# A change to a kernel

A Trainium2 kernel in Tile. Each change is traced through the code before it is run; then its result is given, and at the end why.

## The inputs

From the reference program:

~~~python
D_MODEL = 1024
BATCH = 1
SEQ = 1024
DEPTH = 2
SSD_HEAD_DIM = 64
SSD_WIDTH = D_MODEL
SSD_HEADS = SSD_WIDTH // SSD_HEAD_DIM
SSD_GROUPS = 4
SSD_STATE = 128
SSD_CONV = 4
SSD_CHUNK = 128
SSD_CONV_CH = SSD_WIDTH + 2 * SSD_GROUPS * SSD_STATE
DA_QK_DIM = 64
DA_V_DIM = 128
DA_HEADS = D_MODEL // DA_V_DIM
DA_QK_WIDTH = DA_HEADS * 2 * DA_QK_DIM
DA_WIDTH = DA_HEADS * DA_V_DIM
Q_BLOCK = 128
REL_BUCKETS = 32
REL_MAX_DIST = 128
EVEN_SPLITS = (SSD_WIDTH, SSD_CONV_CH, SSD_HEADS, DA_QK_WIDTH, DA_QK_WIDTH, DA_WIDTH, DA_WIDTH)
EVEN_IN = sum(EVEN_SPLITS)
EVEN_MIX = SSD_WIDTH + DA_WIDTH
HG_HEAD_DIM = 128
HG_WIDTH = 2 * D_MODEL
HG_HEADS = HG_WIDTH // HG_HEAD_DIM
HG_CHUNK = 16
ODD_IN = 4 * HG_WIDTH
N_EVEN = (DEPTH + 1) // 2
N_ODD = DEPTH // 2
EPS = 1e-6
kernel_name = "ssd_diffattn_hgrn2_hybrid"
_first_inputs = setup_inputs
_narrow_inputs = setup_inputs
~~~

The reference program's inputs, by name, type and shape:

~~~text
x: float32 [1, 1024, 1024]
norm_w: float32 [2, 1024]
final_norm_w: float32 [1024]
rel_bias: float32 [32, 8]
even_w_in: float32 [1, 1024, 7184]
even_w_out: float32 [1, 2048, 1024]
conv_w: float32 [1, 4, 2048]
conv_b: float32 [1, 2048]
dt_bias: float32 [1, 16]
A_log: float32 [1, 16]
D_skip: float32 [1, 16]
ssd_norm_w: float32 [1, 1024]
lambda_q1: float32 [1, 64]
lambda_k1: float32 [1, 64]
lambda_q2: float32 [1, 64]
lambda_k2: float32 [1, 64]
subln_w: float32 [1, 128]
odd_w_in: float32 [1, 1024, 8192]
odd_w_out: float32 [1, 2048, 1024]
hgrn_lower_bounds: float32 [2, 2048]
hgrn_norm_w: float32 [1, 128]
~~~

## The kernel

This version passes the check below.

~~~python
import math
from contextlib import ExitStack
import numpy as np
import concourse.bass as bass
import concourse.tile as tile
from concourse import mybir
from concourse._compat import with_exitstack
F32 = mybir.dt.float32
F32R = mybir.dt.float32r
U8 = mybir.dt.uint8
AF = mybir.ActivationFunctionType
ALU = mybir.AluOpType
PSUM = bass.MemoryType.PSUM
DRAM = bass.MemoryType.DRAM
P = 128
L = 1024
D = 1024
NT = L // P
KT = D // P
EPS = 1e-6
NEG = -1.0e30
WB = 256
Z0, X0, B0, C0, DT0 = 0, 1024, 2048, 2560, 3072
AQ0, AK0, AV0, AG0 = 3088, 4112, 5136, 6160
HQ0, HF0, HI0, HG0 = 0, 2048, 4096, 6144
LAM_INIT = 0.8 - 0.6 * math.exp(-0.3 * 0)
def host_consts():
    c = {}
    c["ident"] = np.eye(P, dtype=np.float32)
    c["triu"] = np.triu(np.ones((P, P), np.float32))
    m = np.arange(384)
    rel = 255 - m
    n = np.maximum(rel, 0)
    large = 16 + (np.log(np.maximum(n, 1).astype(np.float32) / np.float32(16))
                  / np.float32(math.log(8.0)) * np.float32(16)).astype(np.int32)
    bucket = np.where(n < 16, n, np.minimum(large, 31))
    oh = np.zeros((33, 384), np.float32)
    oh[bucket, m] = (rel >= 0).astype(np.float32)
    oh[32] = np.where(rel < 0, NEG, 0.0)
    c["onehot"] = oh
    s = (np.arange(P) % 32)[:, None]
    reg = []
    for h, lo, hi in ((1, 0, 1), (2, 0, 2), (4, 2, 4), (4, 0, 2), (8, 0, 8), (16, 8, 16), (16, 0, 8)):
        seg, j = np.meshgrid(np.arange(16 // h), np.arange(h), indexing="ij")
        t = (seg * 2 * h + h + j).reshape(1, -1)
        o = s % (2 * h)
        reg.append(np.tile((s // (2 * h) == t // (2 * h)) & (o >= lo) & (o < hi), (1, NT)))
    c["lvmask"] = np.concatenate(reg, axis=1).astype(np.float32)
    c["dgmask"] = np.tile(s == np.arange(32)[None, :], (1, NT)).astype(np.float32)
    return c
SLOTS = {
    "u": (4096, 16), "w_hi": (8192, 2), "w_lo": (8192, 2), "w_raw": (4096, 2),
    "A": (4096, 11), "V": (4096, 4), "G": (4096, 2), "p0": (4096, 2), "p1": (4096, 1),
    "wT": (4096, 1), "bt": (4096, 1), "o": (2048, 2), "ey": (2048, 1), "th": (2048, 1),
    "cm": (1024, 1), "junk": (512, 1), "ph": (1024, 2),
}
BANKS = {"pj": (1, 2), "s1": (1, 2), "big": (2, 2)}
def bc(ap, shape):
    return ap.broadcast_to(shape)
class Net:
    def __init__(self, ctx, tc, a):
        self.tc, self.nc, self.a = tc, tc.nc, a
        nc = self.nc
        self.const = ctx.enter_context(tc.tile_pool(name="const", bufs=1))
        self.dram = ctx.enter_context(tc.tile_pool(name="dram", bufs=1, space=DRAM))
        self.sb = ctx.enter_context(tc.tile_pool(name="sb", bufs=1))
        self.sm = ctx.enter_context(tc.tile_pool(name="sm", bufs=4))
        self.pp = ctx.enter_context(tc.tile_pool(name="pp", bufs=1, space=PSUM))
        self.wspecs, self.wtiles, self.wpos = [], {}, 0
        self.mhalf = self.const.tile([P, 16], F32, name="mhalf")
        nc.gpsimd.memset(self.mhalf, -0.5)
        self.ident = self.const.tile([P, P], F32, name="ident")
        nc.sync.dma_start(self.ident, a["ident"])
    def t(self, tag, shape, dt=F32):
        assert int(np.prod(shape[1:])) * (1 if dt == U8 else 4) <= SLOTS[tag][0], (tag, shape)
        return self.sb.tile(list(shape), dt, name=tag, tag=tag, bufs=SLOTS[tag][1])
    def ps(self, tag, shape=None):
        n, b = BANKS[tag]
        return self.pp.tile(shape or [P, n * 512], F32, name=tag, tag=tag, bufs=b)
    def _wprep(self, i):
        if i >= len(self.wspecs) or i in self.wtiles:
            return
        nc = self.nc
        src, row0, cols = self.wspecs[i]
        hi = self.t("w_hi", [P, KT, WB], F32R)
        lo = self.t("w_lo", [P, KT, WB], F32R)
        for q in range(2):
            raw = self.t("w_raw", [P, KT // 2, WB])
            k0 = q * (KT // 2)
            o = 0
            for c0, n in cols:
                nc.sync.dma_start(
                    raw[:, :, o:o + n],
                    src[row0 + k0 * P:row0 + (k0 + KT // 2) * P, c0:c0 + n].rearrange(
                        "(k p) n -> p k n", p=P))
                o += n
            hq, lq = hi[:, k0:k0 + KT // 2, :], lo[:, k0:k0 + KT // 2, :]
            if True:
                nc.scalar.copy(hq, raw)
                nc.vector.tensor_tensor(lq, raw, hq.bitcast(F32), op=ALU.subtract)
        self.wtiles[i] = (hi, lo)
    def wnext(self):
        i = self.wpos
        self.wpos += 1
        self._wprep(i)
        self._wprep(i + 1)
        return self.wtiles[i]
    def rstd(self, dst, ss, scale, eps):
        nc = self.nc
        n = ss.shape[-1]
        t = self.sm.tile([P, 16], F32, name="rs_t", bufs=2)
        nc.vector.tensor_scalar(t[:, :n], ss, scale, eps, op0=ALU.mult, op1=ALU.add)
        nc.gpsimd.tensor_tensor(dst, t[:, :n], self.mhalf[:, :n], op=ALU.pow)
    def alloc_u(self):
        return ([self.t("u", [P, L], F32R) for _ in range(KT)],
                [self.t("u", [P, L], F32R) for _ in range(KT)])
    def u_block(self, u, k, hf, blocks, wcol):
        nc = self.nc
        pt = self.ps("s1")
        for j in range(4):
            nc.tensor.transpose(out=pt[:, j * P:(j + 1) * P], in_=blocks[j], identity=self.ident)
        sl = slice(hf * 512, hf * 512 + 512)
        nc.scalar.activation(u[0][k][:, sl], pt, AF.Identity, scale=wcol)
        nc.vector.scalar_tensor_tensor(u[1][k][:, sl], pt, wcol, u[0][k][:, sl].bitcast(F32),
                                       op0=ALU.mult, op1=ALU.subtract)
    def mm_cm(self, out, w, mt, u, hf):
        nc = self.nc
        (wh, wl), (uh, ul) = w, u
        sl = slice(hf * 512, hf * 512 + 512)
        ms = slice(mt * P, mt * P + P)
        n = 0
        for k in range(KT):
            for ww, uu in ((wh, uh), (wh, ul), (wl, uh)):
                nc.tensor.matmul(out, lhsT=ww[:, k, ms], rhs=uu[k][:, sl],
                                 start=(n == 0), stop=(n == 3 * KT - 1))
                n += 1
    def mm_tm(self, out, w, uh, ul):
        nc = self.nc
        wh, wl = w
        n = 0
        for k in range(KT):
            for uu, ww in ((uh, wh), (uh, wl), (ul, wh)):
                nc.tensor.matmul(out, lhsT=uu[k], rhs=ww[:, k, :],
                                 start=(n == 0), stop=(n == 3 * KT - 1))
                n += 1
    def proj_v(self, u):
        nc = self.nc
        w = self.wnext()
        vs = []
        for q in range(2):
            v = self.t("V", [P, 4, WB])
            for j2 in range(2):
                pj = self.ps("pj")
                for j in range(2):
                    sl = slice((q * 4 + j2 * 2 + j) * P, (q * 4 + j2 * 2 + j + 1) * P)
                    self.mm_tm(pj[:, j * WB:j * WB + WB], w, [x[:, sl] for x in u[0]], [x[:, sl] for x in u[1]])
                with self.tc.high_priority(200):
                    nc.scalar.copy(v[:, 2 * j2:2 * j2 + 2, :], pj.rearrange("p (t n) -> p t n", n=WB))
            vs.append(v)
        return lambda c, hh: vs[c // 4][:, c % 4, hh * P:hh * P + P]
    def proj_gate(self, u, tags):
        nc = self.nc
        w = self.wnext()
        gs = []
        for mt in range(2):
            g = self.t(tags[mt], [P, L])
            for hf in range(2):
                sl = slice(hf * 512, hf * 512 + 512)
                pj = self.ps("pj")
                self.mm_cm(pj, w, mt, u, hf)
                self.silu2(g[:, sl], pj)
            gs.append(g)
        return gs
    def silu2(self, out, pj, view=lambda z: z):
        nc = self.nc
        th = self.t("th", [P, 512])
        with self.tc.high_priority(200):
            nc.scalar.activation(th, pj, AF.Tanh, scale=0.5)
            nc.vector.scalar_tensor_tensor(out, view(th), 1.0, view(pj), op0=ALU.add, op1=ALU.mult)
def setup_rows(S):
    nc, a, const = S.nc, S.a, S.const
    S.triu = const.tile([P, P], F32, name="triu")
    nc.sync.dma_start(S.triu, a["triu"])
    S.ones = const.tile([P, P], F32, name="ones")
    nc.gpsimd.memset(S.ones, 1.0)
    plan = [("norm_w", a["norm_w"].rearrange("l (k p) -> (l k) p", p=P), 16),
            ("ssd_norm_w", a["ssd_norm_w"].rearrange("o (k p) -> (o k) p", p=P), 8),
            ("conv_b", a["conv_b"].rearrange("o (k p) -> (o k) p", p=P), 16),
            ("subln_w", a["subln_w"], 1),
            ("hgrn_norm_w", a["hgrn_norm_w"], 1),
            ("lb", a["hgrn_lower_bounds"].rearrange("l (k p) -> (l k) p", p=P), 32)]
    n = sum(x[2] for x in plan)
    rows = S.t("wT", [P, 2, P])
    o, at = 0, {}
    for name, ap, k in plan:
        nc.sync.dma_start(rows[o:o + k, 0, :], ap)
        at[name] = slice(o, o + k)
        o += k
    nc.sync.dma_start(rows[0:64, 1, :], a["conv_w"].rearrange("o w (k p) -> (o w k) p", p=P))
    pt = S.ps("s1")
    nc.tensor.transpose(out=pt[:, :n], in_=rows[:n, 0, :], identity=S.ident[:n, :n])
    nc.tensor.transpose(out=pt[:, P:P + 64], in_=rows[0:64, 1, :], identity=S.ident[:64, :64])
    cols = const.tile([P, n], F32, name="cols")
    nc.vector.tensor_copy(cols, pt[:, :n])
    S.norm_c = cols[:, at["norm_w"]]
    S.ssdw = cols[:, at["ssd_norm_w"]]
    S.cols, S.at = cols, at
    S.convw = const.tile([P, 4, 16], F32, name="convw")
    nc.vector.tensor_scalar(S.convw.rearrange("p w k -> p (w k)"), pt[:, P:P + 64], 0.5, None,
                            op0=ALU.mult)
    S.convb = const.tile([P, 16], F32, name="convb")
    nc.vector.tensor_scalar(S.convb, cols[:, at["conv_b"]], 0.5, None, op0=ALU.mult)
def setup_rest(S):
    nc, a, const = S.nc, S.a, S.const
    cols, at = S.cols, S.at
    S.dcol = const.tile([P, 8], F32, name="dcol")
    for hh in range(2):
        nc.gpsimd.dma_start(S.dcol[64 * hh:64 * hh + 64], bc(a["D_skip"][:, hh::2], [64, 8]))
    S.subw = const.tile([P, 1], F32, name="subw")
    nc.vector.tensor_scalar(S.subw, cols[:, at["subln_w"]], 0.5 * (1.0 - LAM_INIT), None, op0=ALU.mult)
    S.hgw = const.tile([P, 1], F32, name="hgw")
    nc.vector.tensor_scalar(S.hgw, cols[:, at["hgrn_norm_w"]], 0.25, None, op0=ALU.mult)
    lb = cols[:, at["lb"]]
    b0, b1 = lb[:, 0:16], lb[:, 16:32]
    pk = S.t("bt", [P, 1024])
    t = pk[:, 0:128].rearrange("p (a b) -> p a b", b=16)
    nc.vector.tensor_tensor(t[:, 0], b0, b1, op=ALU.max)
    nc.vector.tensor_tensor(t[:, 1], b0, t[:, 0], op=ALU.subtract)
    nc.vector.tensor_tensor(t[:, 2], b1, t[:, 0], op=ALU.subtract)
    nc.scalar.activation(t[:, 1:3], t[:, 1:3], AF.Exp)
    nc.vector.tensor_tensor(t[:, 3], t[:, 1], t[:, 2], op=ALU.add)
    nc.vector.reciprocal(t[:, 4], t[:, 3])
    nc.vector.tensor_tensor(t[:, 1], t[:, 1], t[:, 4], op=ALU.mult)
    nc.vector.tensor_tensor(t[:, 2], t[:, 2], t[:, 4], op=ALU.mult)
    nc.vector.tensor_tensor(t[:, 5], t[:, 1], t[:, 2], op=ALU.add)
    nc.vector.tensor_tensor(t[:, 5], t[:, 5], t[:, 1], op=ALU.subtract)
    S.fB = const.tile([P, 16], F32, name="fB")
    S.fA = const.tile([P, 16], F32, name="fA")
    S.fN = const.tile([P, 16], F32, name="fN")
    nc.vector.tensor_scalar(S.fB, t[:, 5], -0.5, 0.5, op0=ALU.mult, op1=ALU.add)
    nc.vector.tensor_scalar(S.fA, t[:, 5], 0.5, 0.5, op0=ALU.mult, op1=ALU.add)
    nc.vector.tensor_scalar(S.fN, t[:, 5], 0.5, -0.5, op0=ALU.mult, op1=ALU.add)
    lq = pk[:, 128:384].rearrange("p (a b) -> p a b", b=64)
    for i, nm in enumerate(("lambda_q1", "lambda_k1", "lambda_q2", "lambda_k2")):
        nc.gpsimd.dma_start(lq[:, i, :], bc(a[nm], [P, 64]))
    ls = pk[:, 512:514]
    for i in range(2):
        pr = pk[:, 384 + 64 * i:448 + 64 * i]
        nc.vector.tensor_tensor(pr, lq[:, 2 * i], lq[:, 2 * i + 1], op=ALU.mult)
        nc.vector.tensor_reduce(ls[:, i:i + 1], pr, axis=mybir.AxisListType.X, op=ALU.add)
    nc.scalar.activation(ls, ls, AF.Exp)
    S.nlam = const.tile([P, 1], F32, name="nlam")
    nc.vector.tensor_tensor(S.nlam, ls[:, 1:2], ls[:, 0:1], op=ALU.subtract)
    nc.vector.tensor_scalar(S.nlam, S.nlam, -LAM_INIT, None, op0=ALU.add)
    S.far = const.tile([P, 8], F32, name="far")
    nc.gpsimd.dma_start(S.far, bc(a["rel_bias"][31:32, :], [P, 8]))
    S.tz_d = S.dram.tile([8, P * 384], F32, name="tz_d")
    relb = S.t("G", [33, 8])
    nc.gpsimd.memset(relb[32:33], 1.0)
    nc.gpsimd.dma_start(relb[0:32], a["rel_bias"])
    oh = S.t("G", [33, 384])
    nc.gpsimd.dma_start(oh, a["onehot"])
    pe = S.ps("s1")
    nc.tensor.matmul(pe[:8, :384], lhsT=relb, rhs=oh, start=True, stop=True)
    es = S.t("o", [8, 384])
    nc.scalar.copy(es, pe[:8, :384])
    nc.gpsimd.dma_start(S.tz_d.rearrange("h (p w) -> h p w", w=384), bc(es.unsqueeze(1), [8, P, 384]))
def softplus(S, out, x, ax, e, s, s2):
    nc = S.nc
    nc.vector.tensor_scalar(ax, x, -1.0, None, op0=ALU.mult)
    nc.vector.tensor_tensor(ax, ax, x, op=ALU.min)
    nc.scalar.activation(e, ax, AF.Exp)
    nc.vector.tensor_scalar(s2, e, 2.0, None, op0=ALU.add)
    nc.vector.reciprocal(s, s2)
    nc.vector.tensor_tensor(s, s, e, op=ALU.mult)
    nc.vector.tensor_tensor(s2, s, s, op=ALU.mult)
    K = 9
    nc.vector.tensor_scalar(e, s2, 2.0 / (2 * K + 1), None, op0=ALU.mult)
    for k in range(K - 1, 0, -1):
        nc.vector.scalar_tensor_tensor(e, e, 2.0 / (2 * k + 1), s2, op0=ALU.add, op1=ALU.mult)
    nc.vector.scalar_tensor_tensor(e, e, 2.0, s, op0=ALU.add, op1=ALU.mult)
    nc.vector.scalar_tensor_tensor(out, x, 0.0, e, op0=ALU.max, op1=ALU.add)
def dt_stage(S, u):
    nc, a, const = S.nc, S.a, S.const
    raw = S.t("junk", [P, KT, 16])
    nc.sync.dma_start(raw, a["even_w_in"][0, :, DT0:DT0 + 16].rearrange("(k p) n -> p k n", p=P))
    w2 = S.t("cm", [P, KT, 32], F32R)
    nc.scalar.copy(w2[:, :, 0:16], raw)
    nc.vector.tensor_tensor(w2[:, :, 16:32], raw, w2[:, :, 0:16].bitcast(F32), op=ALU.subtract)
    uh, ul = u
    dsb = S.t("wT", [32, L])
    for hf in range(2):
        pd = S.ps("s1")
        n = 0
        for k in range(KT):
            for uu in (uh, ul):
                nc.tensor.matmul(pd[:32], lhsT=w2[:, k, :], rhs=uu[k][:, hf * 512:hf * 512 + 512],
                                 start=(n == 0), stop=(n == 2 * KT - 1))
                n += 1
        nc.scalar.copy(dsb[:, hf * 512:hf * 512 + 512], pd[:32])
    pt = S.ps("s1")
    for c in range(NT):
        nc.tensor.transpose(out=pt[:, c * 32:c * 32 + 32], in_=dsb[:, c * P:c * P + P],
                            identity=S.ident[:32, :32])
    ptv = pt[:, :256].rearrange("p (c n) -> p c n", n=32)
    pk = S.t("bt", [P, 8, P])
    dtb, Ab = pk[:, 6, 0:16], pk[:, 6, 16:32]
    nc.sync.dma_start(dtb, bc(a["dt_bias"], [P, 16]))
    nc.sync.dma_start(Ab, bc(a["A_log"], [P, 16]))
    nc.scalar.activation(Ab, Ab, AF.Exp)
    nc.vector.tensor_scalar(Ab, Ab, -1.0, None, op0=ALU.mult)
    xf, avf = pk[:, 0], pk[:, 5]
    v3 = lambda z: z.rearrange("p (c h) -> p c h", h=16)
    x, av = v3(xf), v3(avf)
    nc.vector.tensor_copy(x, ptv[:, :, 0:16])
    nc.vector.tensor_tensor(x, x, ptv[:, :, 16:32], op=ALU.add)
    nc.vector.tensor_tensor(x, x, bc(dtb.unsqueeze(1), [P, NT, 16]), op=ALU.add)
    S.dt, S.acs, S.tot, S.dec = (z[:, i] for z in [S.t("ph", [P, 2, NT, 16]) for _ in range(2)] for i in range(2))
    softplus(S, S.dt.rearrange("p c h -> p (c h)"), xf, pk[:, 1], pk[:, 2], pk[:, 3], pk[:, 4])
    nc.vector.tensor_tensor(av, S.dt, bc(Ab.unsqueeze(1), [P, NT, 16]), op=ALU.mult)
    pa = S.ps("s1")
    nc.tensor.matmul(pa[:, 0:128], lhsT=S.triu, rhs=avf, start=True, stop=True)
    nc.tensor.matmul(pa[:, 128:256], lhsT=S.ones, rhs=avf, start=True, stop=True)
    nc.vector.tensor_copy(S.acs.rearrange("p c h -> p (c h)"), pa[:, 0:128])
    nc.vector.tensor_copy(S.tot.rearrange("p c h -> p (c h)"), pa[:, 128:256])
    nc.vector.tensor_tensor(S.dec, S.tot, S.acs, op=ALU.subtract)
    nc.scalar.activation(S.dec, S.dec, AF.Exp)
    nc.scalar.activation(S.tot, S.tot, AF.Exp)
    ar = S.t("p1", [16, L])
    for hf in range(2):
        pr = S.ps("s1")
        for j in range(4):
            nc.tensor.matmul(pr[:16, j * P:j * P + P], lhsT=av[:, hf * 4 + j, :], rhs=S.triu,
                             start=True, stop=True)
        nc.vector.tensor_copy(ar[:, hf * 512:hf * 512 + 512], pr[:16])
    S.acs_d = S.dram.tile([16, L], F32, name="acs_d")
    nc.sync.dma_start(S.acs_d, ar)
def ssd_proj(S, u, g):
    nc = S.nc
    def conv(w, cis):
        outs = [S.t("A", [P, L]) for _ in range(2)]
        rps = [S.t("V", [P, L]) for _ in range(2)]
        for hf in range(2):
            for mt in range(2):
                ci = cis[mt]
                pj = S.ps("pj")
                S.mm_cm(pj, w, mt, u, hf)
                sl = slice(hf * 512, hf * 512 + 512)
                with S.tc.high_priority(200):
                    nc.scalar.copy(rps[mt][:, sl], pj)
                    nc.scalar.activation(outs[mt][:, sl], pj, AF.Identity, bias=S.convb[:, ci:ci + 1],
                                         scale=S.convw[:, 3, ci:ci + 1])
        for mt in range(2):
            cv, rp, ci = outs[mt], rps[mt], cis[mt]
            for k in range(2, -1, -1):
                d = 3 - k
                nc.vector.scalar_tensor_tensor(cv[:, d:], rp[:, :L - d], S.convw[:, k, ci:ci + 1], cv[:, d:],
                                               op0=ALU.mult, op1=ALU.add)
            th = S.t("p1", [P, L])
            nc.scalar.activation(th, cv, AF.Tanh)
            nc.vector.scalar_tensor_tensor(cv, th, 1.0, cv, op0=ALU.add, op1=ALU.mult)
        return outs
    xs = conv(S.wnext(), (2 * g, 2 * g + 1))
    if g == 0:
        dt_stage(S, u)
    Bt, Ct = conv(S.wnext(), (8 + g, 12 + g))
    zg = S.proj_gate(u, "AA")
    return xs, Bt, Ct, zg
def ssd_core(S, g, xs, Bt, Ct, zg, ya):
    nc = S.nc
    hs = slice(4 * g, 4 * g + 4)
    st = None
    pod = None
    for c in range(NT):
        cs = slice(c * P, c * P + P)
        R = S.t("G", [P, 4, P])
        nc.sync.dma_start(R, bc(S.acs_d[hs, cs].unsqueeze(0), [P, 4, P]))
        pt = S.ps("s1")
        nc.tensor.matmul(pt[:, 384:512], lhsT=Bt[:, cs], rhs=Ct[:, cs], start=True, stop=True)
        for b in range(2):
            nc.tensor.transpose(out=pt[:, b * P:b * P + P], in_=xs[b][:, cs], identity=S.ident)
        if c < NT - 1:
            nc.tensor.transpose(out=pt[:, 256:384], in_=Bt[:, cs], identity=S.ident)
        pk = S.t("bt" if c % 3 == 2 else "p0", [P, 1024])
        X = pk[:, 0:256].rearrange("p (h d) -> p h d", d=64)
        Xd = pk[:, 256:512].rearrange("p (h d) -> p h d", d=64)
        sn = pk[:, 512:768].rearrange("p (h d) -> p h d", d=64)
        cb, Bk = pk[:, 768:896], pk[:, 896:1024]
        nc.vector.tensor_tensor(X, pt[:, 0:256].rearrange("p (h d) -> p h d", d=64),
                                bc(S.dt[:, c, hs].unsqueeze(2), [P, 4, 64]), op=ALU.mult)
        nc.vector.tensor_tensor(cb, pt[:, 384:512], S.triu, op=ALU.mult)
        for h in range(4):
            nc.vector.tensor_scalar(R[:, h], R[:, h], S.acs[:, c, 4 * g + h:4 * g + h + 1], 0.0,
                                    op0=ALU.subtract, op1=ALU.min)
        nc.scalar.activation(R, R, AF.Exp)
        sc = S.t("wT", [P, 4, P])
        nc.vector.tensor_tensor(sc, R, bc(cb.unsqueeze(1), [P, 4, P]), op=ALU.mult)
        if c % 2 == 0:
            pod = S.ps("big", [P, 2, 2, 256])
        j = (c % 2) * P
        for b in range(2):
            if c > 0:
                nc.tensor.matmul(pod[:, 0, b, j:j + P], lhsT=st[:, 2 * b:2 * b + 2, :], rhs=Ct[:, cs],
                                 start=True, stop=True)
            for hh in range(2):
                nc.tensor.matmul(pod[64 * hh:64 * hh + 64, 1, b, j:j + P], lhsT=X[:, 2 * b + hh],
                                 rhs=sc[:, 2 * b + hh], start=True, stop=True)
        if c < NT - 1:
            nc.gpsimd.tensor_tensor(Xd, X, bc(S.dec[:, c, hs].unsqueeze(2), [P, 4, 64]), op=ALU.mult)
            nc.scalar.copy(Bk, pt[:, 256:384])
            pu = pt[:, 0:256].rearrange("p (h d) -> p h d", d=64)
            nc.tensor.matmul(pu, lhsT=Bk, rhs=Xd, start=True, stop=True)
            if c == 0:
                nc.scalar.copy(sn, pu)
            else:
                nc.vector.tensor_tensor(sn, st, bc(S.tot[:, c, hs].unsqueeze(2), [P, 4, 64]), op=ALU.mult)
                nc.vector.tensor_tensor(sn, sn, pu, op=ALU.add)
            st = sn
        if c % 2 == 1:
            c2 = slice((c - 1) * P, (c + 1) * P)
            ea = S.t("ey", [P, 2, 256])
            for hh in range(2):
                nc.sync.dma_start(ea[64 * hh:64 * hh + 64],
                                  bc(S.acs_d[4 * g + hh:4 * g + 4:2, c2].unsqueeze(0), [64, 2, 256]))
            nc.scalar.activation(ea, ea, AF.Exp)
            t = S.t("o", [P, 2, 256])
            f = P if c == 1 else 0
            nc.vector.tensor_tensor(t[:, :, f:], pod[:, 0, :, f:], ea[:, :, f:], op=ALU.mult)
            nc.vector.tensor_tensor(t[:, :, f:], t[:, :, f:], pod[:, 1, :, f:], op=ALU.add)
            if f:
                nc.vector.tensor_copy(t[:, :, :f], pod[:, 1, :, :f])
            for b in range(2):
                nc.vector.scalar_tensor_tensor(t[:, b], xs[b][:, c2], S.dcol[:, 2 * g + b:2 * g + b + 1],
                                               t[:, b], op0=ALU.mult, op1=ALU.add)
            for b in range(2):
                nc.vector.tensor_tensor(t[:, b], t[:, b], zg[b][:, c2], op=ALU.mult)
            sq = S.t("th", [P, 2, 256])
            nc.scalar.activation(sq, t, AF.Square)
            if g == 0:
                nc.gpsimd.tensor_tensor(S.ysq[:, c2], sq[:, 0], sq[:, 1], op=ALU.add)
            else:
                for b in range(2):
                    nc.gpsimd.tensor_tensor(S.ysq[:, c2], S.ysq[:, c2], sq[:, b], op=ALU.add)
            nc.sync.dma_start(ya[2 * g:2 * g + 2, :, c2].rearrange("b p t -> p b t"), t)
def att_qk(S, u):
    nc = S.nc
    w = S.wnext()
    rows = slice(0, 64), slice(64, 128)
    qs = [S.t("A", [P, L], F32R) for _ in range(2)]
    for hf in range(2):
        sl = slice(hf * 512, hf * 512 + 512)
        pj = S.ps("pj")
        S.mm_cm(pj, w, 0, u, hf)
        for m in range(2):
            q, src = qs[m], pj[rows[m]]
            with S.tc.high_priority(200):
                nc.scalar.activation(q[rows[m], sl], src, AF.Copy, scale=0.125)
                nc.vector.scalar_tensor_tensor(q[rows[1 - m], sl], src, 0.125, q[rows[m], sl].bitcast(F32),
                                               op0=ALU.mult, op1=ALU.subtract)
    kh = S.t("A", [P, L], F32R)
    kbs = [S.t("A", [P, L], F32R) for _ in range(2)]
    for hf in range(2):
        sl = slice(hf * 512, hf * 512 + 512)
        pj = S.ps("pj")
        S.mm_cm(pj, w, 1, u, hf)
        with S.tc.high_priority(200):
            nc.scalar.copy(kh[:, sl], pj)
            for m in range(2):
                nc.vector.tensor_tensor(kbs[m][rows[m], sl], pj[rows[m]], kh[rows[m], sl].bitcast(F32),
                                        op=ALU.subtract)
    for m in range(2):
        nc.gpsimd.dma_start(kbs[m][rows[1 - m]], kh[rows[m]])
    return [(qs[m], kbs[m], qs[m][rows[m]], kh[rows[m]]) for m in range(2)]
def att_core(S, h, qk, V, sg, yb, tail):
    nc = S.nc
    hh = h % 2
    near = S.t("ph" if h % 2 else "cm", [P, 256])
    nc.sync.dma_start(near, S.tz_d[h, 127:127 + P * 383].rearrange("(p w) -> p w", w=383)[:, 0:256])
    def soft(i):
        n = (i + 1) * P
        isl = slice(i * P, i * P + P)
        pp, zz = [], []
        for m in range(2):
            s = S.ps("big")
            for k0 in range(0, n, 512):
                kn = min(512, n - k0)
                for j in range(2):
                    q, k = qk[m][2 * j:2 * j + 2]
                    nc.tensor.matmul(s[:, k0:k0 + kn], lhsT=q[:, isl], rhs=k[:, k0:k0 + kn],
                                     start=(j == 0), stop=(j == 1))
            mx = S.sm.tile([P, 1], F32, name="mx")
            p = S.t(f"p{m}", [P, L])
            f = max(n - 256, 0)
            nc.vector.tensor_tensor_reduce(p[:, f:n], s[:, f:n], near[:, 256 - (n - f):], 1.0, -3.0e38,
                                           op0=ALU.add, op1=ALU.max, accum_out=mx)
            if f:
                mf = S.sm.tile([P, 1], F32, name="mf")
                nc.vector.tensor_tensor_reduce(p[:, :f], s[:, :f], bc(S.far[:, h:h + 1], [P, f]), 1.0, -3.0e38,
                                               op0=ALU.add, op1=ALU.max, accum_out=mf)
                nc.vector.tensor_scalar(mx, mx, mf, -1.0, op0=ALU.max, op1=ALU.mult)
            else:
                nc.vector.tensor_scalar(mx, mx, -1.0, None, op0=ALU.mult)
            z = S.sm.tile([P, 1], F32, name=f"z{m}")
            nc.scalar.activation(p[:, :n], p[:, :n], AF.Exp, bias=mx, accum_out=z)
            pp.append(p)
            zz.append(z)
        r = S.sm.tile([P, 2], F32, name="rr", bufs=8)
        nc.vector.reciprocal(r[:, 0:1], zz[1])
        nc.vector.scalar_tensor_tensor(r[:, 0:1], r[:, 0:1], zz[0], S.nlam, op0=ALU.mult, op1=ALU.mult)
        nc.vector.reciprocal(r[:, 1:2], zz[0])
        nc.vector.scalar_tensor_tensor(pp[0][:, :n], pp[1][:, :n], r[:, 0:1], pp[0][:, :n],
                                       op0=ALU.mult, op1=ALU.add)
        return pp[0], r[:, 1:2]
    def values(i, w, iz, po):
        n = (i + 1) * P
        wT = S.t("wT", [P, L])
        for k0 in range(0, n, 512):
            kn = min(512, n - k0)
            pt = S.ps("s1")
            for j in range(kn // P):
                nc.tensor.transpose(out=pt[:, j * P:j * P + P],
                                    in_=w[:, k0 + j * P:k0 + j * P + P], identity=S.ident)
            nc.scalar.copy(wT[:, k0:k0 + kn], pt[:, :kn])
        for j in range(i + 1):
            nc.tensor.matmul(po[:, i % 4, :], lhsT=wT[:, j * P:j * P + P], rhs=V(j, hh),
                             start=(j == 0), stop=(j == i))
        zis.append(iz)
    def norm(q, po):
        o = S.t("o", [P, 4, P])
        so = S.sm.tile([P, 4], F32, name="so")
        for iq in range(4):
            nc.scalar.activation(o[:, iq], po[:, iq], AF.Copy, scale=zis[iq])
        for iq in range(4):
            jk = S.t("junk", [P, P])
            nc.scalar.activation(jk, o[:, iq], AF.Square, accum_out=so[:, iq:iq + 1])
        ro = S.sm.tile([P, 4], F32, name="ro")
        S.rstd(ro, so, 1.0 / P, EPS)
        nc.vector.tensor_tensor(o, o, bc(ro.unsqueeze(2), [P, 4, P]), op=ALU.mult)
        def tail():
            pt = S.ps("s1")
            for iq in range(4):
                nc.tensor.transpose(out=pt[:, iq * P:iq * P + P], in_=o[:, iq], identity=S.ident)
            sl = slice(q * 512, q * 512 + 512)
            emit_y(S, pt, S.subw, sg[:, sl], yb[:, sl])
        return tail
    zis = []
    po = None
    w = soft(0)
    for i in range(8):
        nxt = soft(i + 1) if i < 7 else None
        if i % 4 == 0:
            po = S.ps("s1", [P, 4, P])
        values(i, *w, po)
        w = nxt
        if i % 4 == 1 and tail is not None:
            tail()
        if i % 4 == 3:
            tail = norm(i // 4, po)
            zis = []
    return tail
def emit_y(S, pt, wcol, gate, dst):
    nc = S.nc
    y = S.t("ey", [P, 512])
    nc.vector.scalar_tensor_tensor(y, pt, wcol, gate, op0=ALU.mult, op1=ALU.mult)
    nc.sync.dma_start(dst, y)
def load_y(S, y_d, hf, wcols, tiles):
    nc = S.nc
    sl = slice(hf * 512, hf * 512 + 512)
    for k in range(0, 16, 2):
        raw = S.t("w_raw", [P, 2, 512])
        nc.sync.dma_start(raw, y_d(k)[:, :, sl].rearrange("b p t -> p b t"))
        for j in range(2):
            tag = "u" if hf == 0 else (["A"] * 9 + ["bt" if wcols is None else "A", "V", "V", "G", "G", "p0", "p0"])[k + j]
            y = S.t(tag, [P, 2, 512], F32R)
            if wcols is not None and k < 8:
                w = wcols[:, k + j:k + j + 1]
                nc.scalar.activation(y[:, 0], raw[:, j], AF.Identity, scale=w)
                nc.vector.scalar_tensor_tensor(y[:, 1], raw[:, j], w, y[:, 0].bitcast(F32),
                                               op0=ALU.mult, op1=ALU.subtract)
            else:
                nc.scalar.copy(y[:, 0], raw[:, j])
                nc.vector.tensor_tensor(y[:, 1], raw[:, j], y[:, 0].bitcast(F32), op=ALU.subtract)
            tiles.append(y)
        yield
def out_half(S, hf, y, x_d, rs_a, finish, own, ahead):
    nc = S.nc
    part = lambda k0, i, t: [z[:, i, t * P:t * P + P] for z in y[k0:k0 + KT]]
    ss = S.sm.tile([P, 4, 4], F32, name="ss4", bufs=2)
    x1s = []
    for cb in range(4):
        x1 = S.t((("V", "V", "A", "A" if rs_a is None else "bt"), ("p1", "wT", "V", "V"))[hf][cb], [P, 4, WB])
        nc.sync.dma_start(x1, x_d[hf * 512:hf * 512 + 512, cb * WB:cb * WB + WB].rearrange(
            "(t p) n -> p t n", p=P))
        x1s.append(x1)
        w = S.wnext()
        for t2 in range(2):
            pa = S.ps("pj", [P, 2, WB])
            ts_ = slice(2 * t2, 2 * t2 + 2)
            for t in range(2):
                S.mm_tm(pa[:, t], w, part(0, 0, 2 * t2 + t), part(0, 1, 2 * t2 + t))
            if rs_a is None:
                nc.vector.tensor_tensor(x1[:, ts_], pa, x1[:, ts_], op=ALU.add)
            else:
                for t in range(2):
                    tok = hf * 4 + 2 * t2 + t
                    nc.vector.scalar_tensor_tensor(x1[:, 2 * t2 + t], pa[:, t], rs_a[:, tok:tok + 1],
                                                   x1[:, 2 * t2 + t], op0=ALU.mult, op1=ALU.add)
    if own is not None:
        next(own)
    for cb in range(4):
        x1 = x1s[cb]
        w = S.wnext()
        pb = S.ps("big", [P, 4, WB])
        for t2 in range(2):
            for t in range(2 * t2, 2 * t2 + 2):
                S.mm_tm(pb[:, t], w, part(KT, 0, t), part(KT, 1, t))
            ts_ = slice(2 * t2, 2 * t2 + 2)
            nc.vector.tensor_tensor(x1[:, ts_], pb[:, ts_], x1[:, ts_], op=ALU.add)
            for t in range(2 * t2, 2 * t2 + 2):
                jk = S.t("cm", [P, WB])
                nc.scalar.activation(jk, x1[:, t], AF.Square, accum_out=ss[:, t, cb:cb + 1])
            if finish.early is not None:
                finish.early(hf, cb, t2, x1[:, ts_])
        if ahead is not None:
            next(ahead)
            next(ahead)
    rss = []
    for t2 in range(2):
        sr = S.sm.tile([P, 2], F32, name="sr2", bufs=4)
        nc.vector.tensor_reduce(sr, ss[:, 2 * t2:2 * t2 + 2], axis=mybir.AxisListType.X, op=ALU.add)
        rs = S.sm.tile([P, 2], F32, name="rs2", bufs=4)
        S.rstd(rs, sr, 1.0 / D, EPS)
        rss += [rs[:, 0:1], rs[:, 1:2]]
    finish(hf, x1s, rss)
def out_both(S, y_d, wcols, x_d, rs_a, finish):
    ys = [], []
    first = load_y(S, y_d, 0, wcols, ys[0])
    for _ in range(7):
        next(first)
    ahead = load_y(S, y_d, 1, wcols, ys[1])
    out_half(S, 0, ys[0], x_d, rs_a, finish, first, ahead)
    out_half(S, 1, ys[1], x_d, rs_a, finish, None, None)
def wspecs(a):
    W, WO = a["even_w_in"][0], a["even_w_out"][0]
    specs = []
    for g in range(4):
        specs += [(W, 0, [(X0 + g * WB, WB)]), (W, 0, [(B0 + g * P, P), (C0 + g * P, P)]),
                  (W, 0, [(Z0 + g * WB, WB)])]
    for h in range(8):
        specs.append((W, 0, [(AQ0 + h * P, P), (AK0 + h * P, P)]))
        if h == 0:
            specs.append((W, 0, [(AV0, WB)]))
        if h % 2 == 0:
            specs.append((W, 0, [(AG0 + h * P, WB)]))
        elif h < 7:
            specs.append((W, 0, [(AV0 + (h + 1) * P, WB)]))
    out = lambda w: [(w, half * D, [(cb * WB, WB)]) for _ in range(2) for half in range(2)
                     for cb in range(4)]
    l0 = specs + out(WO)
    W, WO = a["odd_w_in"][0], a["odd_w_out"][0]
    specs = []
    for h in range(16):
        specs.append((W, 0, [(HQ0 + h * P, P), (HF0 + h * P, P)]))
        if h == 0:
            specs.append((W, 0, [(HI0, WB)]))
        if h % 2 == 0:
            specs.append((W, 0, [(HG0 + h * P, WB)]))
        elif h < 15:
            specs.append((W, 0, [(HI0 + (h + 1) * P, WB)]))
    return l0, specs + out(WO)
def norm_first(S, x, wcol):
    nc = S.nc
    u = S.alloc_u()
    for hf in range(2):
        xs = []
        if hf:
            S._wprep(0)
        for j in range(4):
            t = hf * 4 + j
            xt = S.t("A", [P, D])
            nc.sync.dma_start(xt, x[t * P:t * P + P, :])
            jk = S.t("p0", [P, D])
            ss = S.sm.tile([P, 1], F32, name="ss1")
            if j % 2:
                nc.vector.tensor_tensor_reduce(jk, xt, xt, 1.0, 0.0, op0=ALU.mult, op1=ALU.add, accum_out=ss)
            else:
                nc.scalar.activation(jk, xt, AF.Square, accum_out=ss)
            rs = S.sm.tile([P, 1], F32, name="rs1")
            S.rstd(rs, ss, 1.0 / D, EPS)
            nc.vector.tensor_scalar(xt, xt, rs, None, op0=ALU.mult)
            xs.append(xt)
        if hf == 0:
            setup_rows(S)
            wcol = wcol(S)
        for k in range(KT):
            S.u_block(u, k, hf, [z[:, k * P:k * P + P] for z in xs], wcol[:, k:k + 1])
    return u
def next_norm(S, u, x1_d, wcol):
    nc = S.nc
    def finish(hf, x1s, rs):
        for cb, x1 in enumerate(x1s):
            nc.scalar.dma_start(x1_d[hf * 512:hf * 512 + 512, cb * WB:cb * WB + WB].rearrange(
                "(t p) n -> p t n", p=P), x1)
            if hf == 0:
                xn = [S.t("o", [P, 2, WB]) for _ in range(2)]
            else:
                xn = S.t("G", [P, 4, WB])
                xn = [xn[:, 0:2], xn[:, 2:4]]
            for t in range(4):
                if t % 2:
                    nc.scalar.activation(xn[t // 2][:, t % 2], x1[:, t], AF.Copy, scale=rs[t])
                else:
                    nc.vector.tensor_scalar(xn[t // 2][:, t % 2], x1[:, t], rs[t], None, op0=ALU.mult)
            for j in range(2):
                k = 2 * cb + j
                if u[0] is None:
                    u[0], u[1] = S.alloc_u()
                S.u_block(u, k, hf, [xn[t // 2][:, t % 2, j * P:j * P + P] for t in range(4)], wcol[:, k:k + 1])
    finish.early = None
    return finish
def layer0(S, x, x1_d, u1):
    nc, a = S.nc, S.a
    ya = S.dram.tile([8, P, L], F32, name="ya")
    yb = S.dram.tile([8, P, L], F32, name="yb")
    u = norm_first(S, x, lambda S: S.norm_c[:, 0:8])
    for g in range(4):
        pr = ssd_proj(S, u, g)
        if g == 0:
            setup_rest(S)
            S.ysq = S.t("V", [P, L])
        ssd_core(S, g, *pr, ya)
    pz = S.ps("s1")
    for c in range(NT):
        nc.tensor.matmul(pz[:, c:c + 1], lhsT=S.ysq[:, c * P:c * P + P], rhs=S.ones[:, 0:1],
                         start=True, stop=True)
    rsa = S.const.tile([P, NT], F32, name="rsa")
    S.rstd(rsa, pz[:, 0:NT], 1.0 / D, 4.0 * EPS)
    V = sg = tail = None
    for h in range(8):
        qk = att_qk(S, u)
        if h == 0:
            V = Vn = S.proj_v(u)
        if h % 2 == 0:
            V = Vn
            sg = S.proj_gate(u, (("G", "G"), ("bt", "G"), ("G", "bt"), ("G", "G"))[h // 2])
        elif h < 7:
            Vn = S.proj_v(u)
        tail = att_core(S, h, qk, V, sg[h % 2], yb[h], tail)
    tail()
    out_both(S, lambda k: ya[k:k + 2] if k < 8 else yb[k - 8:k - 6], S.ssdw, x, rsa,
             next_norm(S, u1, x1_d, S.norm_c[:, 8:16]))
def layer1(S, x1_d, u, out):
    nc, a = S.nc, S.a
    yo = S.dram.tile([16, P, L], F32, name="yo")
    dgm = S.t("ph", [P, 256])
    nc.gpsimd.dma_start(dgm, a["dgmask"])
    lvm = S.t("ph", [P, 7 * 32]).bitcast(U8).rearrange("p (l n) -> p l n", l=7)
    for o, n in ((0, 4), (4, 3)):
        lvf = S.t("th", [P, n * P])
        nc.gpsimd.dma_start(lvf, a["lvmask"][:, o * P:(o + n) * P])
        nc.vector.tensor_copy(lvm[:, o:o + n], lvf.rearrange("p (l n) -> p l n", n=P))
    atts = []
    for i in range(2):
        t = S.t("G", [P, NT, P])
        nc.gpsimd.memset(t, 0.0)
        atts.append(t)
    tail = None
    for h in range(16):
        w = S.wnext()
        f, k = (S.t("A", [P, L]) for _ in range(2))
        g1 = []
        for hf in range(2):
            sl = slice(hf * 512, hf * 512 + 512)
            pj = S.ps("pj")
            S.mm_cm(pj, w, 0, u, hf)
            g1.append(S.t("A", [P, 16, 48]))
            S.silu2(g1[hf][:, :, 0:32], pj, lambda z: z.rearrange("p (b t) -> p b t", t=32))
            pj = S.ps("pj")
            S.mm_cm(pj, w, 1, u, hf)
            th = S.t("th", [P, 512])
            with S.tc.high_priority(200):
                nc.scalar.activation(th, pj, AF.Tanh, scale=0.5)
            nc.vector.tensor_scalar(f[:, sl], th, S.fB[:, h:h + 1], S.fA[:, h:h + 1],
                                    op0=ALU.mult, op1=ALU.add)
            nc.gpsimd.tensor_scalar(k[:, sl], th, S.fN[:, h:h + 1], S.fB[:, h:h + 1],
                                    op0=ALU.mult, op1=ALU.add)
        if tail is not None:
            tail()
        if h == 0:
            V = Vn = S.proj_v(u)
        if h % 2 == 0:
            V = Vn
            g2 = S.proj_gate(u, "AA")
        elif h < 15:
            Vn = S.proj_v(u)
        tail = hgrn_core(S, h, g1, f, k, V, g2[h % 2], atts[h % 2], lvm, dgm, yo)
    tail()
    fws = []
    for i in range(2):
        fw = S.t("o", [P, 512])
        nc.gpsimd.dma_start(fw, bc(a["final_norm_w"][i * 512:i * 512 + 512].unsqueeze(0), [P, 512]))
        fws += [fw[:, 0:WB], fw[:, WB:]]
    def early(hf, cb, t2, x1):
        nc.vector.tensor_tensor(x1, x1, bc(fws[cb].unsqueeze(1), [P, 2, WB]), op=ALU.mult)
    def finish(hf, x1s, rs):
        for t in range(4):
            for cb, x1 in enumerate(x1s):
                if cb == 3:
                    nc.scalar.activation(x1[:, t], x1[:, t], AF.Copy, scale=rs[t])
                else:
                    nc.vector.tensor_scalar(x1[:, t], x1[:, t], rs[t], None, op0=ALU.mult)
            for cb, x1 in enumerate(x1s):
                if t % 2:
                    cs = slice(cb * WB, cb * WB + WB)
                    r0 = hf * 512 + (t - 1) * P
                    (nc.sync if cb % 2 else nc.scalar).dma_start(
                        out[r0:r0 + 2 * P, cs].rearrange("(t p) n -> p t n", p=P), x1[:, t - 1:t + 1])
    finish.early = early
    out_both(S, lambda k: yo[k:k + 2], None, x1_d, None, finish)
def hgrn_core(S, hd, g1, f, K, V, g2, att, lvm, dgm, yo):
    nc = S.nc
    hh = hd % 2
    Q = S.t("p0", [P, L])
    T = S.t("p1", [P, L])
    Ts, o2 = {1: f}, 0
    for h in (1, 2, 4, 8, 16, 32, 64):
        Ts[2 * h] = T[:, o2:o2 + L // (2 * h)]
        o2 += L // (2 * h)
    def halves(z, h):
        v = z.rearrange("p (n two h) -> p n two h", two=2, h=h)
        return v[:, :, 0, :], v[:, :, 1, :]
    def up_q(h):
        t0, t1 = halves(Ts[h], 1)
        q = halves(Q, h)[1]
        nc.vector.tensor_tensor(q, q, bc(t0, [P, L // (2 * h), h]), op=ALU.mult)
        nc.vector.tensor_tensor(Ts[2 * h].unsqueeze(2), t0, t1, op=ALU.mult)
    def up_k(h):
        k = halves(K, h)[0]
        nc.vector.tensor_tensor(k, k, bc(halves(Ts[h], 1)[1], [P, L // (2 * h), h]), op=ALU.mult)
    def take(dst, h, hf):
        nc.scalar.copy(dst, halves(Q[:, hf * 512:hf * 512 + 512], h)[1])
    def far(g, h, hf):
        t = Ts[h // 2].rearrange("p (n four) -> p n four", four=4)
        n = 512 // (2 * h)
        nc.vector.tensor_tensor(g[:, 2].rearrange("p (n h) -> p n h", h=h),
                                halves(Q[:, hf * 512:hf * 512 + 512], h)[1],
                                bc(t[:, hf * n:hf * n + n, 1:2], [P, n, h]), op=ALU.mult)
    def weights(dst, rhs):
        for c in range(NT):
            for b in range(4):
                blk = c * 4 + b
                nc.tensor.matmul(dst(slice(32 * b, 32 * b + 32), c), lhsT=K[:, blk * 32:blk * 32 + 32],
                                 rhs=rhs(blk // 16, blk % 16), start=True, stop=True)
    big = S.ps("big")
    l1 = big[:, 0:384].rearrange("p (c t) -> p c t", t=48)
    l2 = big[:, 512:896].rearrange("p (r n) -> p r n", n=P)
    for hf in range(2):
        v = lambda z: z[:, hf * 512:hf * 512 + 512].rearrange("p (b t) -> p b t", t=32)
        nc.vector.tensor_tensor(v(Q), g1[hf][:, :, 0:32], v(f), op=ALU.mult)
        nc.scalar.copy(g1[hf][:, :, 32:48], halves(Q[:, hf * 512:hf * 512 + 512], 1)[1].rearrange(
            "p (b t) one -> p b (t one)", t=16))
    weights(lambda ps, c: l1[ps, c], lambda hf, b: g1[hf][:, b])
    up_q(1)
    up_k(1)
    def pair_of_levels(dst, h):
        gs = [S.t("A", [P, 3, 256]) for _ in range(2)]
        for hf in range(2):
            take(gs[hf][:, 0].rearrange("p (n h) -> p n h", h=h), h, hf)
        up_q(h)
        for hf in range(2):
            take(gs[hf][:, 1].rearrange("p (n h) -> p n h", h=2 * h), 2 * h, hf)
            far(gs[hf], 2 * h, hf)
        weights(lambda ps, c: dst[ps, :, c * 16:c * 16 + 16], lambda hf, b: gs[hf][:, :, b * 16:b * 16 + 16])
        up_q(2 * h)
        up_k(h)
        up_k(2 * h)
    pair_of_levels(l2, 2)
    lv2 = S.ps("big")
    l3 = lv2[:, 512:896].rearrange("p (r n) -> p r n", n=P)
    pair_of_levels(l3, 8)
    for c in range(NT):
        for b in range(2):
            s0 = c * P + 64 * b
            nc.tensor.matmul(lv2[64 + 32 * b:96 + 32 * b, c * 32:c * 32 + 32],
                             lhsT=K[:, s0:s0 + 32], rhs=Q[:, s0 + 32:s0 + 64], start=True, stop=True)
    up_q(32)
    up_k(32)
    for c in range(NT):
        s0 = c * P
        nc.tensor.matmul(lv2[0:64, c * 64:c * 64 + 64],
                         lhsT=K[:, s0:s0 + 64], rhs=Q[:, s0 + 64:s0 + P], start=True, stop=True)
    up_q(64)
    up_k(64)
    tp = Ts[128]
    cm = S.t("cm", [P, NT, 32])
    cmf = cm.rearrange("p c t -> p (c t)")
    nc.vector.tensor_tensor(cm, l1[:, :, 0:32], dgm.rearrange("p (c t) -> p c t", t=32), op=ALU.mult)
    nc.vector.copy_predicated(cm.rearrange("p c (t two) -> p c t two", two=2)[:, :, :, 1],
                              lvm[:, 0].rearrange("p (c t) -> p c t", t=16), l1[:, :, 32:48])
    for i, h, src in ((1, 2, l2[:, 0]), (2, 4, l2[:, 1]), (3, 4, l2[:, 2]),
                      (4, 8, l3[:, 0]), (5, 16, l3[:, 1]), (6, 16, l3[:, 2])):
        v = lambda z: z.rearrange("p (n h) -> p n h", h=h)
        nc.vector.copy_predicated(halves(cmf, h)[1], v(lvm[:, i]), v(src))
    for b in range(4):
        nc.vector.tensor_copy(att[32 * b:32 * b + 32, :, 32 * b:32 * b + 32], cm[32 * b:32 * b + 32])
    for b in range(2):
        nc.scalar.copy(att[64 * b:64 * b + 32, :, 64 * b + 32:64 * b + 64],
                       lv2[64 + 32 * b:96 + 32 * b, 0:256].rearrange("p (c t) -> p c t", t=32))
    nc.scalar.copy(att[0:64, :, 64:128], lv2[0:64, 0:512].rearrange("p (c t) -> p c t", t=64))
    Kt = S.t("wT", [P, NT, P])
    st = S.t("bt", [P, NT, P])
    for q in range(2):
        n = 4 - q
        pk = S.ps("s1", [P, 4, P])
        for j in range(n):
            c = q * 4 + j
            nc.tensor.transpose(out=pk[:, j, :], in_=K[:, c * P:c * P + P], identity=S.ident)
        nc.scalar.copy(Kt[:, q * 4:q * 4 + n], pk[:, :n])
    for q in range(2):
        pu = S.ps("s1", [P, 4, P])
        for j in range(4 - q):
            c = q * 4 + j
            nc.tensor.matmul(pu[:, j, :], lhsT=Kt[:, c, :], rhs=V(c, hh), start=True, stop=True)
        for j in range(4 - q):
            c = q * 4 + j
            if c == 0:
                nc.vector.tensor_copy(st[:, 1], pu[:, 0])
            else:
                nc.vector.scalar_tensor_tensor(st[:, c + 1], st[:, c], tp[:, c:c + 1], pu[:, j],
                                               op0=ALU.mult, op1=ALU.add)
    po = S.ps("big", [P, NT, P])
    for c in range(NT):
        cs = slice(c * P, c * P + P)
        nc.tensor.matmul(po[:, c, :], lhsT=att[:, c, :], rhs=V(c, hh), start=True, stop=(c == 0))
        if c > 0:
            nc.tensor.matmul(po[:, c, :], lhsT=Q[:, cs], rhs=st[:, c], start=False, stop=True)
    def tail():
        for q in range(2):
            qs = slice(q * 4, q * 4 + 4)
            so = S.sm.tile([P, 4], F32, name="so")
            for j in range(4):
                jk = S.t("junk", [P, P])
                nc.scalar.activation(jk, po[:, q * 4 + j], AF.Square, accum_out=so[:, j:j + 1])
            ro = S.sm.tile([P, 4], F32, name="ro")
            S.rstd(ro, so, 0.25 / P, EPS)
            on = S.t("o", [P, 4, P])
            nc.vector.tensor_tensor(on, po[:, qs], bc(ro.unsqueeze(2), [P, 4, P]), op=ALU.mult)
            pt = S.ps("s1")
            for j in range(4):
                nc.tensor.transpose(out=pt[:, j * P:j * P + P], in_=on[:, j], identity=S.ident)
            sl = slice(q * 512, q * 512 + 512)
            emit_y(S, pt, S.hgw, g2[:, sl], yo[hd, :, sl])
    return tail
@with_exitstack
def trunk_kernel(ctx, tc, a, out):
    S = Net(ctx, tc, a)
    w0, w1 = wspecs(a)
    S.wspecs = w0 + w1
    x1_d = S.dram.tile([L, D], F32, name="x1_d")
    u1 = [None, None]
    layer0(S, a["x"][0], x1_d, u1)
    layer1(S, x1_d, u1, out)
_INS = ["x", "norm_w", "final_norm_w", "rel_bias", "even_w_in", "even_w_out", "conv_w", "conv_b", "dt_bias",
        "A_log", "D_skip", "ssd_norm_w", "lambda_q1", "lambda_k1", "lambda_q2", "lambda_k2", "subln_w",
        "odd_w_in", "odd_w_out", "hgrn_lower_bounds", "hgrn_norm_w"]
def kernel(**inputs):
    import concourse.bacc as _bacc
    from concourse.bass_utils import run_bass_kernel_spmd as _run
    nc = _bacc.Bacc("TRN2", target_bir_lowering=False, num_devices=1)
    arrays, args = {}, {}
    full = {n: np.ascontiguousarray(inputs[n]) for n in _INS}
    full.update(host_consts())
    for name, v in full.items():
        arrays[f"in_{name}"] = v
        args[name] = nc.dram_tensor(f"in_{name}", v.shape, mybir.dt.from_np(v.dtype), kind="ExternalInput").ap()
    out = nc.dram_tensor("out_x", (1, L, D), F32, kind="ExternalOutput").ap()
    with tile.TileContext(nc, schedule_with_timeline_sim=True) as tc:
        trunk_kernel(tc, args, out[0])
    r = _run(nc, [arrays], core_ids=[0])
    return r.results[0]["out_x"]
~~~

## The check

Each version is built for the chip and then run in the instruction-level simulator with its race detector on. The run must end, and the outputs must be finite and agree with the reference within bounds. A version can fail by a data race, a semaphore race, a deadlock, NaN or inf, wrong values, a read of memory that it has not written, or a refusal by the build. The simulator fills memory that was never written with NaN and refuses most reads of bytes that still belong to an earlier tile. Tile gives a tile its slot at its first write; tiles of one tag take their slots in the order in which the code first writes them, while other ready work may be reordered; a deadlock over slots is found when the kernel is built.

## Change 1, to the kernel above

~~~diff
--- before.py
+++ after.py
@@ -134,15 +134,13 @@
                 nc.tensor.matmul(out, lhsT=ww[:, k, ms], rhs=uu[k][:, sl],
                                  start=(n == 0), stop=(n == 3 * KT - 1))
                 n += 1
-    def mm_tm(self, out, w, uh, ul):
+    def mm_tm(self, out, w, uh, ul, ks=range(KT)):
         nc = self.nc
         wh, wl = w
-        n = 0
-        for k in range(KT):
-            for uu, ww in ((uh, wh), (uh, wl), (ul, wh)):
+        for k in ks:
+            for j, (uu, ww) in enumerate(((uh, wh), (uh, wl), (ul, wh))):
                 nc.tensor.matmul(out, lhsT=uu[k], rhs=ww[:, k, :],
-                                 start=(n == 0), stop=(n == 3 * KT - 1))
-                n += 1
+                                 start=(k == 0 and j == 0), stop=(k == KT - 1 and j == 2))
     def proj_v(self, u):
         nc = self.nc
         w = self.wnext()
@@ -566,10 +564,10 @@
 def load_y(S, y_d, hf, wcols, tiles):
     nc = S.nc
     sl = slice(hf * 512, hf * 512 + 512)
-    for k in range(0, 16, 2):
-        raw = S.t("w_raw", [P, 2, 512])
-        nc.sync.dma_start(raw, y_d(k)[:, :, sl].rearrange("b p t -> p b t"))
-        for j in range(2):
+    for k, n in [(k, 2) for k in range(0, 14, 2)] + [(14, 1), (15, 1)]:
+        raw = S.t("w_raw", [P, n, 512])
+        nc.sync.dma_start(raw, y_d(k, n)[:, :, sl].rearrange("b p t -> p b t"))
+        for j in range(n):
             tag = "u" if hf == 0 else (["A"] * 9 + ["bt" if wcols is None else "A", "V", "V", "G", "G", "p0", "p0"])[k + j]
             y = S.t(tag, [P, 2, 512], F32R)
             if wcols is not None and k < 8:
@@ -592,6 +590,8 @@
         nc.sync.dma_start(x1, x_d[hf * 512:hf * 512 + 512, cb * WB:cb * WB + WB].rearrange(
             "(t p) n -> p t n", p=P))
         x1s.append(x1)
+        if cb == 2 and own is not None:
+            next(own)
         w = S.wnext()
         for t2 in range(2):
             pa = S.ps("pj", [P, 2, WB])
@@ -605,25 +605,37 @@
                     tok = hf * 4 + 2 * t2 + t
                     nc.vector.scalar_tensor_tensor(x1[:, 2 * t2 + t], pa[:, t], rs_a[:, tok:tok + 1],
                                                    x1[:, 2 * t2 + t], op0=ALU.mult, op1=ALU.add)
-    if own is not None:
-        next(own)
-    for cb in range(4):
-        x1 = x1s[cb]
-        w = S.wnext()
-        pb = S.ps("big", [P, 4, WB])
-        for t2 in range(2):
-            for t in range(2 * t2, 2 * t2 + 2):
-                S.mm_tm(pb[:, t], w, part(KT, 0, t), part(KT, 1, t))
-            ts_ = slice(2 * t2, 2 * t2 + 2)
-            nc.vector.tensor_tensor(x1[:, ts_], pb[:, ts_], x1[:, ts_], op=ALU.add)
-            for t in range(2 * t2, 2 * t2 + 2):
-                jk = S.t("cm", [P, WB])
-                nc.scalar.activation(jk, x1[:, t], AF.Square, accum_out=ss[:, t, cb:cb + 1])
-            if finish.early is not None:
-                finish.early(hf, cb, t2, x1[:, ts_])
-        if ahead is not None:
-            next(ahead)
-            next(ahead)
+    yb = lambda t: (part(KT, 0, t), part(KT, 1, t))
+    for cbs in ((0, 1), (2, 3)):
+        ws, pbs = {}, {}
+        early = cbs if own is not None and cbs[0] == 0 else ()
+        for cb in early:
+            ws[cb], pbs[cb] = S.wnext(), S.ps("big", [P, 4, WB])
+            for t in (0, 2):
+                S.mm_tm(pbs[cb][:, t], ws[cb], *yb(t), ks=range(KT - 1))
+        if early:
+            next(own)
+        for cb in early:
+            for t in (0, 2):
+                S.mm_tm(pbs[cb][:, t], ws[cb], *yb(t), ks=range(KT - 1, KT))
+        for cb in cbs:
+            if cb not in early:
+                ws[cb], pbs[cb] = S.wnext(), S.ps("big", [P, 4, WB])
+            x1, w, pb = x1s[cb], ws[cb], pbs[cb]
+            for t2 in range(2):
+                for t in range(2 * t2, 2 * t2 + 2):
+                    if t % 2 or cb not in early:
+                        S.mm_tm(pb[:, t], w, *yb(t))
+                ts_ = slice(2 * t2, 2 * t2 + 2)
+                nc.vector.tensor_tensor(x1[:, ts_], pb[:, ts_], x1[:, ts_], op=ALU.add)
+                for t in range(2 * t2, 2 * t2 + 2):
+                    jk = S.t("cm", [P, WB])
+                    nc.scalar.activation(jk, x1[:, t], AF.Square, accum_out=ss[:, t, cb:cb + 1])
+                if finish.early is not None:
+                    finish.early(hf, cb, t2, x1[:, ts_])
+            for _ in range(2 if cb < 3 else 3):
+                if ahead is not None:
+                    next(ahead)
     rss = []
     for t2 in range(2):
         sr = S.sm.tile([P, 2], F32, name="sr2", bufs=4)
@@ -747,7 +759,7 @@
             Vn = S.proj_v(u)
         tail = att_core(S, h, qk, V, sg[h % 2], yb[h], tail)
     tail()
-    out_both(S, lambda k: ya[k:k + 2] if k < 8 else yb[k - 8:k - 6], S.ssdw, x, rsa,
+    out_both(S, lambda k, n: (ya if k < 8 else yb)[k % 8:k % 8 + n], S.ssdw, x, rsa,
              next_norm(S, u1, x1_d, S.norm_c[:, 8:16]))
 def layer1(S, x1_d, u, out):
     nc, a = S.nc, S.a
@@ -816,7 +828,7 @@
                     (nc.sync if cb % 2 else nc.scalar).dma_start(
                         out[r0:r0 + 2 * P, cs].rearrange("(t p) n -> p t n", p=P), x1[:, t - 1:t + 1])
     finish.early = early
-    out_both(S, lambda k: yo[k:k + 2], None, x1_d, None, finish)
+    out_both(S, lambda k, n: yo[k:k + n], None, x1_d, None, finish)
 def hgrn_core(S, hd, g1, f, K, V, g2, att, lvm, dgm, yo):
     nc = S.nc
     hh = hd % 2
~~~

### Trace

1. Hunks in order.
- `mm_tm` gains `ks=range(KT)`. Its start flag becomes `k == 0 and j == 0`, and its stop flag `k == KT - 1 and j == 2`.
- `load_y` now runs nine trips: seven of two tiles, then (14, 1) and (15, 1). `raw` is `[P, n, 512]` on tag `w_raw`, and `y_d` takes `(k, n)`.
- The first loop of `out_half` takes `next(own)` at `cb == 2`.
- The second loop becomes pairs `(0, 1)` and `(2, 3)`. In half 0, pair (0, 1) opens both `big` tiles, calls `wnext()` twice, and runs t = 0 and 2 for k 0..6. It then takes `next(own)` and finishes k = 7. `ahead` is stepped 2, 2, 2, 3.
- Two `out_both` lambdas take `(k, n)`.

2. Flags of `mm_tm`. For a full call, the old n == 0 is k = 0, j = 0. The old n == 23 is k = 7, j = 2. Callers that pass no `ks` therefore issue the same 24 matmuls. The split calls issue 21 (start on the first) and then 3 (stop on the last), so one group spans two calls.

3. Do two open groups share a PSUM bank? `pb` is `[P, 4, WB]` fp32, 1024 bytes per t. So t = 0, 1 lie in the first 2 KiB bank and t = 2, 3 in the second. The early groups are t = 0 and t = 2, one per bank. The Trainium skill's PSUM page says that a `first_mm` clears the bits of its whole bank. The start for t = 1 comes after the k = 7 matmuls of t = 0, which are already issued on the in-order TensorE, so no partial sum is lost. `BANKS["big"]` has 2 buffers, and cb 0 and 1 take one each. Cb 2 takes its buffer after cb 0 has been evacuated. Clean on banks.

4. List lengths. `out_both` steps `first` seven times, loading k = 0..13. The step at `cb == 2` loads tile 14, giving 15 entries. The early `yb(t)` slices `y[8:16]`, which holds 7 entries, and `ks=range(7)` reads indices 0..6, so it stays in range. After `next(own)` there are 16 entries and `yb(t)` is evaluated again, so index 7 exists. The first loop reads only `y[0:8]`. Nine trips are consumed by 7 + 1 + 1, and for `ahead` by 2+2+2+3 = 9, so no StopIteration is raised.

5. DRAM slices. For k = 12, n = 2: `yb[4:6]`. For k = 14: `yb[6:7]`. For k = 15: `yb[7:8]`. For k = 6: `ya[6:8]`. These are right. The layer 1 form `yo[k:k + n]` is right too. With n = 1 the rearranged source is `[P, 1, 512]`, matching `raw`. The tag index `k + j` is 14 and 15 for the last trips, the same tags as before.

6. Weight slots with two `wnext()` calls pending. Let b be the first weight of half 0 of `out_both`. The first loop uses b..b+3. At cb = 3, `wnext` runs `_wprep(b+3)` and `_wprep(b+4)`. Early cb 0: `wnext` returns b+4 and prepares b+5. `w_hi` has 2 slots, so b+5 takes the slot of b+3, whose matmuls are all written already and need only `y[0:8]`. Early cb 1: `wnext` returns b+5 and runs `_wprep(b+6)`. Its `hi` and `lo` need the slots of b+4.

7. When is b+4 released? Its remaining accessors are the k = 7 matmuls of t = 0, 2 and the full groups of t = 1, 3, all written after `next(own)`. Each k = 7 matmul has `lhsT=uu[7]`, which is `y[15]`. A late release is not a fault by itself, since the first write of `hi` for b+6 may simply be delayed. The question is whether `y[15]` depends on anything behind that write.

8. Where does `y[15]` come from? The ninth trip of `load_y` does `raw = S.t("w_raw", [P, n, 512])`, then a DMA into it, then `nc.scalar.copy(y[:, 0], raw[:, j])`. In both layers k = 15 takes the else branch. Tag `w_raw` is `(4096, 2)`: two slots. Order of first writes on that tag around this point:
- b+5: raw q0, raw q1
- b+6: raw q0, raw q1 (from the second early `wnext()`)
- raw of tile 15 (from `next(own)`)

9. Run by hand. The b+5 raws drain, because the slots of b+3 become free. Raw q0 of b+6 takes one slot and q1 takes the other, both written by DMA. Raw of tile 15 is next on the tag and needs q0 of b+6 released. The readers of that q0 are `nc.scalar.copy(hq, raw)` and `nc.vector.tensor_tensor(lq, raw, hq.bitcast(F32), ...)`. The copy is the first write of `w_hi` for b+6, and it needs the slot of b+4. Raw q1 has the same kind of readers, writing the second half of the same `hi`, so it cannot free its slot either.

10. Closing the circle:
- raw 15 waits for a `w_raw` slot held by b+6
- b+6's raws wait for the `w_hi` slot of b+4
- `w_hi` b+4 waits for its k = 7 matmuls
- those matmuls wait for `y[15]`
- `y[15]` waits for raw 15

Can reordering avoid it? Tiles of one tag are first written in code order, so raw 15 cannot pass the raws of b+6. The `w_hi` slots are held by b+4 and b+5, and b+5 also has k = 7 matmuls that need `y[15]`. `_wprep(b+6)` does not return early: `wspecs` for layer 0 has 16 output entries, so b+6 exists and is not yet in `wtiles`. No line breaks the cycle.

11. Compare the old order. `next(own)` stood after the `wnext` of cb = 3, whose preparation of b+4 needed only b+2, and b+2 reads `y[0:8]`. The circle therefore did not exist there. The new step at `cb == 2` is harmless in the same way: the pending preparation is b+2, needing b, whose matmuls use `y[0:8]`.

12. Remaining places. Half 1 passes `own=None`, so `early` is empty and the loop has the old order. In half 0, pair (2, 3) takes `wnext` one at a time. The third `next(ahead)` at cb = 3 comes after all weights of the half. `x1s` and `ss` are indexed as before.

13. Weighing. The arithmetic, banks and indices all hold. The slot cycle through `w_raw` and `w_hi` in half 0 of layer 0 does not depend on the schedule, and slot deadlocks are found at the build, before any value is computed. The forecast is a deadlock.

Verdict before the run: it deadlocks (chance of passing: 4 in 100).

### Result

The version deadlocked.

~~~text
DeadlockException: Deadlock detected!
Tile w_raw_9309 (needed by I-9310, InstDMACopy from kernel.py::569) is waiting for a slot of tag 'w_raw' (without tag= or offset=, a tile's tag is its name) of pool 'sb' (bufs=2); all of that tag's slots are held by w_raw_9258, w_raw_9262.
Tile w_hi_9256 (needed by I-9260, InstTensorCopy from kernel.py::99) is waiting for a slot of tag 'w_hi' (without tag= or offset=, a tile's tag is its name) of pool 'sb' (bufs=2); all of that tag's slots are held by w_hi_9091, w_hi_9203.
If the tiles on a line above must be live at the same time, raise bufs= for their tag or give some of them another tag.
  line 989, in kernel: with tile.TileContext(nc, schedule_with_timeline_sim=True) as tc:
~~~

## Trying a fix

Steps 8 to 10 found it: `w_raw_9309` is tile 15's raw, `w_raw_9258` and `w_raw_9262` are b+6's raws, and `w_hi_9256` waits on `w_hi_9091` (b+4) and `w_hi_9203` (b+5). A repair must keep early `wnext()` from preparing b+6 before `next(own)`.

~~~diff
--- before.py
+++ after.py
@@ -100,9 +100,10 @@
                 nc.vector.tensor_tensor(lq, raw, hq.bitcast(F32), op=ALU.subtract)
         self.wtiles[i] = (hi, lo)
-    def wnext(self):
+    def wnext(self, ahead=True):
         i = self.wpos
         self.wpos += 1
         self._wprep(i)
-        self._wprep(i + 1)
+        if ahead:
+            self._wprep(i + 1)
         return self.wtiles[i]
     def rstd(self, dst, ss, scale, eps):
@@ -611,5 +612,5 @@
         early = cbs if own is not None and cbs[0] == 0 else ()
         for cb in early:
-            ws[cb], pbs[cb] = S.wnext(), S.ps("big", [P, 4, WB])
+            ws[cb], pbs[cb] = S.wnext(cb == 0), S.ps("big", [P, 4, WB])
             for t in (0, 2):
                 S.mm_tm(pbs[cb][:, t], ws[cb], *yb(t), ks=range(KT - 1))
@@ -622,4 +623,6 @@
             if cb not in early:
                 ws[cb], pbs[cb] = S.wnext(), S.ps("big", [P, 4, WB])
+            elif cb:
+                S._wprep(S.wpos)
             x1, w, pb = x1s[cb], ws[cb], pbs[cb]
             for t2 in range(2):
~~~

Tile 15's raw now follows only b+5's raws, whose `w_hi` slot needs b+3 and `y[0:8]`. B+6 is prepared after all matmuls of cb 0 are written, as in the passing kernel, and cb 2 finds it in `wtiles`. No tile or byte is added. The remaining risk is that the split groups, never run so far, lose bits if the scheduler moves t = 1 ahead of t = 0's last matmuls; queue order in one bank should prevent it. Chance of passing: 86 in 100.

The patched version passed the check.

The run confirms that the slot cycle is gone and that the split groups give values within bounds; the patched version was not run on a chip. The patch cures the fault and keeps all the early matmuls of cb 0 and cb 1. It gives up preparing b+6 before `next(own)`: that preparation now follows the matmuls of cb 0 and two `ahead` steps, as in the passing kernel. Keeping b+6 back is one repair and not the only one, as "must" in the plan suggests: a staging slot for tile 15's raw that b+6 cannot hold, from a tag of its own or a larger `bufs`, would also break the circle if SBUF has the room.

## Why change 1 failed

The deciding rule is in the stated check: tiles of one tag are first written in code order. With only two `w_raw` slots, both filled by the staging of b+6, a load that the held weights b+4 and b+5 need cannot stand behind that staging, because the staging drains only when one of them gives up its slot.

Before the change, each preparation pending at `next(own)` needed the slot of a weight whose readers use `y[0:8]` alone.

On a chip. The build stops while the instructions are being ordered, so no program exists and nothing reaches a chip.

The trace in hindsight. The forecast of a deadlock was right. Steps 9 and 10 decided it, and they hold. Step 13 names layer 0, but layer 1 calls the same `out_half` with `own` set, so the cycle stands in its half 0 too. Recounted: nine trips as 7 + 1 + 1 and 2 + 2 + 2 + 3, 21 + 3 matmuls per split group, 16 output weights per layer. The pass of the patched version agrees with steps 2 to 5 on flags, banks, list lengths and slices.

To carry over. When a change pulls a weight prefetch ahead of a tile load that shares its staging tag, list the first writes on that tag in code order. Then ask whether the prefetch's staging leaves the later load no slot of that tag, and whether the slot that the prefetch itself waits for is held by work that needs that load. Both must be true for this deadlock.
